# A change to a kernel

A Trainium2 kernel in raw Bass. Each change is traced through the code before it is run; then its result is given, and at the end why.

## The inputs

From the reference program:

~~~python
D_MODEL = 1024
BATCH = 1
SEQ = 256
DEPTH = 2
GRID_W = 64
CTX_LEN = 256
N_MIXERS = 2
N_HYENA = (DEPTH + N_MIXERS - 1) // N_MIXERS
N_MLSTM = DEPTH // N_MIXERS
N_SUB = 3
N_MOD = 3 * N_SUB
D_FF = 2816
NORM_EPS = 1e-6
POS_BASE = 10000.0
HY_ORDER = 2
HY_SHORT = 3
HY_EMB = 33
HY_BANDS = (HY_EMB - 1) // 2
HY_FILT_HIDDEN = 64
HY_DECAY_SLOW = -math.log(1e-2) / 1.5
HY_DECAY_FAST = -math.log(1e-2) / 0.3
ML_INNER = 2 * D_MODEL
ML_HEADS = 4
ML_HEAD_DIM = ML_INNER // ML_HEADS
ML_QKV_BLOCK = 4
ML_CONV = 3
ML_CHUNK = 64
ML_NORM_EPS = 1e-5
ML_FGATE_BIAS_LO = 3.0
ML_FGATE_BIAS_HI = 6.0
kernel_name = 'hyena_mlstm_macaron_dit'
~~~

The reference program's inputs, by name, type and shape:

~~~text
x: float32 [1, 256, 1024]
c: float32 [1, 1024]
ctx: float32 [1, 256, 1024]
c_ctx: float32 [1024]
ada_w: float32 [2, 1024, 9216]
ada_b: float32 [2, 9216]
norm_g: float32 [2, 3, 1024]
final_g: float32 [1024]
ffn_w_in: float32 [2, 2, 1024, 5632]
ffn_w_out: float32 [2, 2, 2816, 1024]
hy_w_in: float32 [1, 1024, 3072]
hy_b_in: float32 [1, 3072]
hy_conv_w: float32 [1, 3, 3072]
hy_conv_b: float32 [1, 3072]
hy_f_w1: float32 [1, 33, 64]
hy_f_b1: float32 [1, 64]
hy_f_w2: float32 [1, 64, 64]
hy_f_b2: float32 [1, 64]
hy_f_w3: float32 [1, 64, 4096]
hy_f_b3: float32 [1, 4096]
hy_f_freq: float32 [1, 2, 64]
hy_log_decay: float32 [1, 2, 2, 1024]
hy_skip: float32 [1, 2, 1024]
hy_w_out: float32 [1, 1024, 1024]
hy_b_out: float32 [1, 1024]
ml_w_up: float32 [1, 1024, 4096]
ml_conv_w: float32 [1, 3, 2048]
ml_conv_b: float32 [1, 2048]
ml_w_q: float32 [1, 512, 4, 4]
ml_w_k: float32 [1, 512, 4, 4]
ml_w_v: float32 [1, 512, 4, 4]
ml_w_gate: float32 [1, 6144, 16]
ml_b_gate: float32 [1, 16]
ml_norm_g: float32 [1, 2048]
ml_skip: float32 [1, 2048]
ml_w_down: float32 [1, 2048, 1024]
~~~

## The kernel

This version passes the check below. Parts that the changes do not touch are left out, as marked.

~~~python
import math
from contextlib import ExitStack
import numpy as np
import concourse.bass as bass
from concourse import mybir
F32 = mybir.dt.float32
F32R = mybir.dt.float32r
ALU = mybir.AluOpType
ACT = mybir.ActivationFunctionType
P = 128
D = 1024
KT = D // P
# ... lines 13 to 38 left out
def column_places():
    at, n = {}, 0
    for name, k in (("norm_g", 48), ("final_g", 8), ("hy_b_in", 24), ("hy_conv_w", 72), ("hy_conv_b", 24),
                    ("hy_skip", 16), ("hy_b_out", 8), ("ml_conv_w", 48), ("ml_conv_b", 16), ("ml_norm_g", 16),
                    ("ml_skip", 16), ("ada_b", 144), ("cond", 16), ("f_freq", 2), ("f_b1", 1), ("f_b2", 1),
                    ("b_gate", 4), ("mean_w", 1), ("eps_norm", 1), ("eps_ml", 1), ("eps_filt", 1),
                    ("neg_t", 2), ("tap_mask", 2), ("one", 1), ("cond_sel", 2), ("gate_sel", 16), ("warm", 1)):
# ... lines 46 to 48 left out
def build(nc, dram):
    at, n_vec = column_places()
    with ExitStack() as ctx:
# ... lines 52 to 57 left out
        def over(name, shape, offset, dt=F32):
            return nc.alloc_sbuf_tensor_at(name, shape, dt, offset=offset)
# ... lines 60 to 72 left out
        scr_at = place[0]
        scratch = fixed("scratch", [P, 24, TOK])
        tmp_at = place[0]
        place[0] += 8192
        kst_at = place[0]
        place[0] += 32768
        vec = fixed("vec", [P, n_vec])
        mods = fixed("mods", [P, 144, 2])
        mod_cols = mods[:].rearrange("p a b -> p (a b)")
        coef_a = fixed("coef_a", [P, NSUB, KT, 2])
        coef_g = fixed("coef_g", [P, NSUB, KT, 2])
        ident = fixed("ident", [P, P])
        ones = fixed("ones", [P, P])
        cols4 = fixed("cols4", [P, 2, 4])
        cond_pad = fixed("cond_pad", [P, KT, 32])
        rnorm = fixed("rnorm", [P, 2, KT])
        assert place[0] <= nc.sbuf_usable_end, place[0] - nc.sbuf_usable_end
        def col(name, i=0, n=1):
            return vec[:, at[name] + i:at[name] + i + n]
        hidden = scratch
        silu_g = over("silu_g", [P, 2, TOK], tmp_at)
        ada_part = over("ada_part", [P, 512], tmp_at + 4096)
        cond_bc = over("cond_bc", [P, 2, D], ada_at)
        ada_w = over("ada_w", [P, 2, D], ada_at + 8192)
        ada_prod = over("ada_prod", [P, D], scr_at + FT * TOK * 4)
        nrm = scr_at + 32768
        tn = over("tn", [P, 4, TOK], nrm)
        sq = over("sq", [P, 2, TOK], nrm + 8192)
        diag = over("diag", [P, 4, P], nrm + 12288)
        sq_sum = over("sq_sum", [P, TOK], nrm + 14336)
        w3aug = over("w3aug", [P, 2, 2, 512], scr_at)
        edecay = over("edecay", [P, 2, 2, 512], scr_at + 8192)
        fsd = over("fsd", [P, 2, 2, 512], scr_at + 16384)
        dft_f = over("dft_f", [P, 2, 2, P], scr_at + 24576)
        pos = over("pos", [P, KT, LAT], scr_at + 32768)
        window = over("window", [P, 2, 2, 512], w_lo_at + 4 * BLK)
        fmlp = over("fmlp", [P, 4, 256], act_at)
        fk = over("fk", [P, 2, 2, 512], act_at + 4096)
        hsq = over("hsq", [P, 3, 2, TOK], act_at + 12288)
        fsq = over("fsq", [P, 2, 2, 512], act_at + 24576)
        fk3 = over("fk3", [P, 2, 2, 512], scr_at)
        fsq3 = over("fsq3", [P, 2, 2, 512], scr_at + 8192)
        fsmall = over("fsmall", [P, 384], tmp_at)
        ada_in = [ada_raw[:, 0], ada_raw[:, 1], over("ada_in2", [P, 4, 512], w_hi_at + 4 * BLK)[:],
                  over("ada_in3", [P, 4, 512], kst_at + 16384)[:], over("ada_in4", [P, 4, 512], kst_at + 24576)[:]]
        kst = over("kst", [P, 2, 4, D], kst_at)
        hyp = scratch
        pad = over("pad", [P, 2, 2, 258], tmp_at)
        dft_h = over("dft_h", [P, 2, 2, P], act_at + 24576)
        dft_i = over("dft_i", [P, 2, 2, 256], act_at + 28672)
        zt = over("zt", [P, 2, 2, 512], act_at)
        zf = over("zf", [P, 2, 4, 512], act_at + 8192)
        pwa = over("pwa", [P, 2, 512], tmp_at)
        gb = over("gb", [P, KT, 2], tmp_at + 6144)
        pwb = over("pwb", [P, 2, 512], tmp_at + 4096)
        wg4 = over("wg4", [P, 3, IT, 4, 16], kst_at)
        w4 = over("w4", [P, 3, IT, 4], kst_at + 24576)
        v_tok = over("v_tok", [P, 4, INNER], kst_at)
        score = over("score", [P, HEADS, 2, TOK], scr_at)
        xs = over("xs", [P, IT, LAT], scr_at + 16384)
        xc_head = over("xc_head", [P, HT, TOK], scr_at + 32768)
        q_head = over("q_head", [P, HT, LAT], scr_at + 40960)
        xc = over("xc", [P, 2, TOK], scr_at + 45056)
        bd = over("bd", [P, 2, HT, 3, P], ada_at)
        zs = over("zs", [P, IT, LAT], scr_at + 32768)
        row_i = over("row_i", [P, 2, TOK], tmp_at)
        row_f = over("row_f", [P, 2, TOK], tmp_at + 4096)
        row_c = over("row_c", [P, 2, TOK], ada_at)
        row_d = over("row_d", [P, 2, TOK], ada_at + 4096)
        row_e = over("row_e", [P, 2, TOK], ada_at + 8192)
        row_g = over("row_g", [P, 2, TOK], ada_at + 12288)
        gsum = over("gsum", [P, TOK], ada_at + 12288)
        mask = over("mask", [P, 2, P], ada_at + 14336)
        pd = [over("pd0", [P, 2, TOK], tmp_at), over("pd1", [P, 2, TOK], ada_at + 4096)]
        w_comb = over("w_comb", [P, IT, 2, 16], tmp_at + 4160)
        ht = [over(f"ht{j}", [P, KT, TOK], act_at + 16384 * j)[:, :, 0:CTX] for j in range(2)]
        pt = over("pt", [P, 2, 4, P], tmp_at + 4096)
        acols = cond_pad[:].rearrange("p k c -> p (k c)")
        ym = over("ym", [P, IT, LAT], scr_at)
        out_sb = over("out_sb", [P, KT, LAT], scr_at)
# ... lines 153 to 161 left out
        ada_used, ada_evac, ada_cols, ada_mods = sem("ada_used"), sem("ada_evac"), sem("ada_cols"), sem("ada_mods")
# ... lines 163 to 174 left out
        f_pe, f_act, f_dve = sem("filter_pe"), sem("filter_act"), sem("filter_dve")
# ... lines 176 to 181 left out
        bd_loaded = [sem("bd_loaded0"), sem("bd_loaded1")]
        xm_ready, xc_step, xc_ready, xs_done = sem("xm_ready"), sem("xc_step"), sem("xc_ready"), sem("xs_done")
        m_done, m_evac, q_done, q_evac = sem("m_done"), sem("m_evac"), sem("q_done"), sem("q_evac")
        v_done, v_evac, gates_out = sem("v_done"), sem("v_evac"), sem("gates_out")
        sc_done, sc_evac, z_evac = sem("sc_done"), sem("sc_evac"), sem("z_evac")
        sel_done, row_act, row_dve = sem("sel_done"), sem("row_act"), sem("row_dve")
        rcol_done, rcol_ready, bc_done, a_dve, a_exp = (
            sem("rcol_done"), sem("rcol_ready"), sem("bc_done"), sem("a_dve"), sem("a_exp"))
        pt_done, pt_evac, pv_done, pv_evac, stat_done = (
            sem("pt_done"), sem("pt_evac"), sem("pv_done"), sem("pv_evac"), sem("stat_done"))
        hn_norm = sem("hn_norm")
        hn_std, hn_ready, hnt_done, ym_step, ym_ready = (
            sem("hn_std"), sem("hn_ready"), sem("hnt_done"), sem("ym_step"), sem("ym_ready"))
        out_ready = sem("out_ready")
        IN_BEFORE = [0, 11, 15, 26, 37, 45]
        OUT_BLOCKS = [G_FFN[0] + 22, G_HYOUT, G_FFN[1] + 22, G_FFN[2] + 22, G_MLDN, G_FFN[3] + 22]
        OUT_N = [NFO, 4, NFO, NFO, 8, NFO]
        NORM_BLOCKS = [0] + [g + n for g, n in zip(OUT_BLOCKS, OUT_N)]
        def ss_col(n, t, w):
            return ps[:, t:t + w, 0] if n else ps[:, 0, t:t + w]
        def spectrum_banks(u, part):
            return ((6, 7), (4, 0) if u == 3 else (2, 3))[part]
        def rb_bank(n):
            return 6 if n else 4
        def inv_bank(st):
            return 0 if st == 7 else 4
        SKIP_BANKS = (5, 7, 4, 6)
        ROW = {s: i + 1 for i, s in enumerate(
            ("zero", "gsum0", "gsum1", "i0", "f0", "i1", "f1", "abs", "lf", "cum0", "cum1", "cum2", "cum3", "g",
             "max0", "max1", "max2", "max3", "m"))}
        PE_F = {s: i + 1 for i, s in enumerate(
            ["mlp0", "mlp1", "taps0_0", "taps0_1",
             "taps1_0", "im0", "re0", "taps1_1", "sums0",
             "taps2_0", "im1", "re1", "taps2_1", "sums1",
             "taps3_0", "im2", "re2", "taps3_1", "sums2",
             "sums3", "im3", "re3"])}
# ... lines 218 to 232 stand in the diff
        block = ctx.enter_context(nc.Block())
        @block.sync
        def _(sp):
            def load_w(g, i=0):
                if g >= 2:
                    sp.wait_ge(w_lo_done, g - 1 + 2 * i)
                src = dram["w_stream"][g] if isinstance(i, int) else \
                    dram["w_stream"][bass.ds(g + 2 * i, 1)].rearrange("a p n -> (a p) n")
                sp.dma_start(w_raw[:, g % 2, :], src).then_inc(w_loaded[g % 2], 16)
            def load_pairs(g, n):
                with sp.Fori(0, n) as i:
                    load_w(g, i)
                    load_w(g + 1, i)
            sp.dma_start(fsmall[:], dram["fsmall"]).then_inc(s_mlp, 16)
            sp.dma_start(vec[:], dram["vec"]).then_inc(s_mlp, 16)
            def filter_unit(u):
                if u >= 2:
                    sp.wait_ge(f_pe, PE_F[f"taps{u - 2}_1"])
                    sp.wait_ge(f_act, ACT_F[f"window{u - 2}_1"])
                sp.dma_start(w3aug[0:FILT + 1, u % 2], dram["w3aug"][u]).then_inc(s_w3[u], 16)
                sp.dma_start(edecay[:, u % 2].rearrange("p d c -> p (d c)"),
                             dram["log_decay"][u].to_broadcast([P, 1024])).then_inc(s_decay[u], 16)
            filter_unit(0)
            sp.dma_start(dft_f[:], dram["dft_f"]).then_inc(s_fdft, 16)
            filter_unit(1)
            sp.dma_start(ones[:], dram["ones"]).then_inc(s_const, 16)
            sp.dma_start(ident[:], dram["ident"]).then_inc(s_const, 16)
            filter_unit(2)
            sp.dma_start(h[:], dram["tokens"]).then_inc(s_tok, 16)
            sp.dma_start(pos[:], dram["pos"]).then_inc(s_pos, 16)
            filter_unit(3)
            load_w(0)
            load_w(1)
            load_pairs(2, 22)
            load_w(46)
            sp.wait_ge(w_used, G_HYOUT)
# ... lines 269 to 298 left out
        def _(pool):
# ... lines 300 to 331 left out
        def _(act):
# ... lines 333 to 339 left out
            def squares(n, cols):
                act.activation(col("warm"), col("one"), ACT.Sqrt)
# ... lines 342 to 354 left out
            def root(n, cols):
                w = (cols.stop - cols.start) // P
                act.wait_ge(ss_done, n + 1)
                act.activation(cols4[:, 0, 0:w], ss_col(n, 0, w), ACT.Sqrt, bias=col("eps_norm")).then_inc(std_ready, 1)
            def affine(n, cols):
                if n == 0:
                    act.wait_ge(ada_mods, 2)
# ... lines 362 to 370 left out
            def ffn_in(f, cols, first_out):
# ... lines 372 to 384 left out
                if f > 0:
                    act.activation(col("warm"), col("one"), ACT.Silu)
                step(0)
                if f == 0:
                    spectrum_odd(3, 1)
                    spectrum_odd(3, 0)
                    act.activation(rnorm[:].rearrange("p o c -> p (o c)"), ps[:, 5, 16:32], ACT.Sqrt,
                                   bias=col("eps_filt")).then_inc(f_act, 1)
# ... lines 393 to 426 left out
            act.activation(cond_pad[:, :, 0:2], col("cond", 0, 16).rearrange("p (k c) -> p k c", c=2),
                           ACT.Silu).then_inc(cond_ready, 1)
            def sine(stage):
                act.wait_ge(f_dve, DVE_F[f"arg{stage}_6"])
# ... lines 431 to 433 left out
                e = edecay[:, u % 2]
                act.activation(e, e, ACT.Exp).then_inc(f_act, 1)
            def windows(u, t):
                act.wait_ge(f_act, ACT_F[f"decay{u}"])
                if u > 0:
                    act.wait_ge(f_dve, DVE_F[f"taps{u - 1}_1"])
                for dr in range(2):
                    last = act.activation(window[:, dr, t], edecay[:, u % 2, dr], ACT.Exp, scale=col("neg_t", t))
                last.then_inc(f_act, 1)
            def ada_copy(q):
                act.wait_ge(ada_used, 2 * q + 2)
                if q > 0:
                    act.wait_ge(ada_cols, q)
                act.activation(ada_part[:], ps[:, 4, :], ACT.Copy).then_inc(ada_evac, 1)
            def tap_squares(u):
                act.wait_ge(f_dve, DVE_F[f"taps{u}_1"])
                if u > 0:
                    act.wait_ge(f_pe, PE_F[f"sums{u - 1}"])
                act.activation((fsq3 if u == 3 else fsq)[:], (fk3 if u == 3 else fk)[:], ACT.Square).then_inc(f_act, 1)
            def token_squares(b):
                act.wait_ge(h_ready, 2 * b + 2)
                act.activation(sq[:] if b == 3 else hsq[:, b], h[:, 2 * b:2 * b + 2, :], ACT.Square).then_inc(f_act, 1)
            def spectrum_odd(u, part):
                act.wait_ge(f_pe, PE_F[f"{('re', 'im')[part]}{u}"])
                act.activation(kst[:, u // 2, 2 * part + 1, u % 2 * 512:u % 2 * 512 + 512], ps[:, spectrum_banks(u, part)[1], :],
                               ACT.Copy).then_inc(f_act, 1)
            sine(0)
            sine(1)
            decay(0)
            windows(0, 0)
            windows(0, 1)
            decay(1)
            for u in range(3):
                tap_squares(u)
                if u > 0:
                    decay(u + 1)
# ... lines 470 to 487 stand in the diff
                return lambda b, i: hidden[:, bass.ds(2 * b + 4 * i, 2), cols]
            def ffn(f, n, cols):
                first, rest = out_proj(n, cols, hidden_tiles(cols), lambda e, b: e.wait_ge(in_free, 2 * f + b + 1))
                ffn_in(f, cols, first)
                rest()
                squares(n + 1, cols)
            affine(0, ALLC)
            tap_squares(3)
            act.wait_ge(cond_loaded, 16)
            act.activation(cond_bc[:], cond_bc[:], ACT.Silu).then_inc(cond_rows, 1)
            ffn(0, 0, ALLC)
            affine(1, ALLC)
            def hy_in(j, i=0):
                for t in range(2):
                    tile = 2 * j + t
                    if tile == 0:
                        act.wait_ge(pad_zero, 1)
                    if t == 0:
                        act.wait_ge(w_used, G_HYIN + j + 1 + 2 * i)
                    if j > 0:
                        act.wait_ge(conv_step, 3 * (tile - 1) + 12 * i)
                    act.activation(pad[:, t, :, 1:257],
                                   ps[:, 2 * (j % 2) + t, :].rearrange("p (s n) -> p s n", s=2), ACT.Identity,
                                   bias=vec[:, bass.ds(at["hy_b_in"] + tile + 4 * i, 1)]).then_inc(pad_ready, 1)
                split_w(G_HYIN + j + 2, i)
            hy_in(0)
            hy_in(1)
            with act.Fori(0, 5) as i:
                hy_in(2, i)
                hy_in(3, i)
            for st in range(8):
                act.wait_ge(t_done, st + 1)
                if st >= 2:
                    act.wait_ge(fwd_done, 2 * st - 2)
                act.activation(zt[:, st % 2], ps[:, 6:8, :], ACT.Copy).then_inc(t_evac, 1)
                act.wait_ge(fwd_done, 2 * st + 1)
# ... lines 524 to 594 left out
            act.activation(row_c[R], row_c[R], ACT.Ln, bias=col("one")[R]).then_inc(row_act, 1)
# ... lines 596 to 618 left out
            def deviation(g):
                act.wait_ge(stat_done, 8 * (g + 1))
                act.activation(acols[:, 152 + 4 * g:156 + 4 * g],
                               acols[:, 64 + 8 * g:72 + 8 * g].rearrange("p (a b) -> p a b", b=2)[:, :, 1],
                               ACT.Sqrt, bias=col("eps_ml")).then_inc(hn_std, 1)
# ... lines 624 to 668 left out
        def _(dve):
# ... lines 670 to 684 left out
            def ada_bias(q):
                dve.wait_ge(ada_cols, q + 1)
                b = vec[:, bass.ds(at["ada_b"] + 4 * q, 4)].rearrange("p (a b) -> p a b", b=1)
                dve.tensor_tensor(mods[:, bass.ds(4 * q, 4), :], ps[:, 5, 0:8].rearrange("p (a b) -> p a b", b=2),
                                  b.to_broadcast([P, 4, 2]), ALU.add).then_inc(ada_mods, 1)
# ... lines 690 to 699 left out
            def biased(t, n):
                m = mods[:, t:t + n, :]
                b = col("ada_b", t, n).rearrange("p (a b) -> p a b", b=1).to_broadcast([P, n, 2])
                return dve.tensor_tensor(m, m, b, ALU.add)
            def scales(n):
                if n == 0:
                    dve.wait_ge(ada_mods, ADA_PAIRS)
# ... lines 707 to 710 left out
                g = col("norm_g", 8 * n, 8).rearrange("p (a b) -> p a b", b=1).to_broadcast([P, KT, 2])
                dve.scalar_tensor_tensor(coef_a[:, n], mods[:, 24 * n + 8:24 * n + 16, :], 1.0, g,
                                         ALU.add, ALU.mult).then_inc(coef_a_ready, 1)
# ... lines 714 to 732 left out
            def scaled(n, cols, final=False):
# ... lines 734 to 737 left out
                def lo(k):
                    dve.wait_ge(uhi_ready, 8 * n + k + 1)
                    if n == 0 and k == 4:
                        dve.wait_ge(f_pe, PE_F["sums2"])
                    for c, cd in SEQS:
                        if c.start >= cols.start:
                            last = dve.scalar_tensor_tensor(act_lo[:, k, c], tn[:, k % 4, c],
                                                            mods[:, 24 * n + k, cd:cd + 1],
                                                            act_hi[:, k, c].bitcast(F32), ALU.add, ALU.subtract)
                    last.then_inc(u_ready, 1)
                for k in range(KT):
                    if final:
                        dve.scalar_tensor_tensor(out_sb[:, k, :], h[:, k, cols], col("final_g", k), ps[:, rb, cols],
# ... lines 751 to 763 left out
            def add_squares(n, m, cols):
# ... lines 765 to 767 left out
                dve.tensor_tensor(sq_sum[:, cols], sq[:, 0, cols] if m == 1 else sq_sum[:, cols],
                                  sq[:, m % 2, cols], ALU.add).then_inc(sq_added, 1)
# ... lines 770 to 798 left out
            def out_proj(o, cols):
# ... lines 800 to 818 left out
                def rest(c0=None):
# ... lines 820 to 835 left out
                    for m in range(KT):
                        dve.wait_ge(y_done, 8 * o + m + 1)
                        for c, cd in SEQS:
                            if c.start >= cols.start:
                                last = dve.scalar_tensor_tensor(h[:, m, c], ps[:, m, c], coef_g[:, o, m, cd:cd + 1],
                                                                h[:, m, c], ALU.mult, ALU.add)
# ... lines 842 to 844 left out
                        if m >= 2:
                            add_squares(o + 1, m - 1, cols)
                return first, rest
            def ffn(f, n, cols, c0=0, n_ada=0, between=None):
                first, rest = out_proj(n, cols)
                if n_ada:
                    dve.wait_ge(cond_rows, 1)
                ffn_in(f, cols, first, c0, n_ada, between)
                rest(c0 + 4 * NFI if n_ada == NFI else None)
            dve.memset(cond_pad[:], 0.0).then_inc(cond_zero, 1)
            dve.memset(fmlp[FILT:FILT + 1, 3, :], 1.0).then_inc(f_dve, 1)
            dve.wait_ge(s_mlp, 32)
            two_pi = 2 * math.pi
            c1 = 6.28125
            c2 = float(np.float32(np.round((two_pi - c1) * 2 ** 22) / 2 ** 22))
            c3 = float(np.float32(two_pi - c1 - c2))
            pi32 = float(np.nextafter(np.float32(math.pi), np.float32(0)))
            magic = 1.5 * 2 ** 23
            X, N = fmlp[0:FILT, 0, :], fmlp[0:FILT, 1, :]
            for stage in range(2):
                n = DVE_F[f"arg{stage}_0"] - 1
                dve.wait_ge(f_pe, PE_F[f"mlp{stage}"])
                bias = col("f_b1" if stage == 0 else "f_b2")[0:FILT]
                dve.tensor_scalar(X, ps[0:FILT, 2, 0:256], bias, col("f_freq", stage)[0:FILT],
                                  ALU.add, ALU.mult).then_inc(f_dve, 1)
                dve.wait_ge(f_dve, n + 1)
                dve.tensor_scalar(N, X, 1.0 / two_pi, magic, ALU.mult, ALU.add).then_inc(f_dve, 1)
                dve.wait_ge(f_dve, n + 2)
                dve.tensor_scalar(N, N, magic, None, ALU.subtract).then_inc(f_dve, 1)
                dve.wait_ge(f_dve, n + 3)
                dve.scalar_tensor_tensor(X, N, -c1, X, ALU.mult, ALU.add).then_inc(f_dve, 1)
                dve.wait_ge(f_dve, n + 4)
                dve.scalar_tensor_tensor(X, N, -c2, X, ALU.mult, ALU.add).then_inc(f_dve, 1)
                dve.wait_ge(f_dve, n + 5)
                dve.scalar_tensor_tensor(X, N, -c3, X, ALU.mult, ALU.add).then_inc(f_dve, 1)
                dve.wait_ge(f_dve, n + 6)
                dve.tensor_scalar(X, X, pi32, -pi32, ALU.min, ALU.max).then_inc(f_dve, 1)
            def taps(u, t):
                dve.wait_ge(f_act, ACT_F[f"window{u}_{t}"])
                dve.wait_ge(f_pe, PE_F[f"taps{u}_{1 if u == 3 else t}"])
                k = fk3 if u == 3 else fk
                dve.tensor_tensor(k[:, 0, t], ps[:, 2 * t, :], window[:, 0, t], ALU.mult)
                dve.scalar_tensor_tensor(k[:, 1, t], ps[:, 2 * t + 1, :], col("tap_mask", t), window[:, 1, t],
                                         ALU.mult, ALU.mult).then_inc(f_dve, 1)
            def sum_diff(u):
                dve.wait_ge(f_dve, DVE_F[f"taps{u}_1"])
                if u > 0:
                    dve.wait_ge(f_pe, PE_F[f"re{u - 1}"])
                k = fk3 if u == 3 else fk
                dve.tensor_tensor(fsd[:, 1], k[:, 0], k[:, 1], ALU.subtract).then_inc(f_dve, 1)
                dve.tensor_tensor(fsd[:, 0], k[:, 0], k[:, 1], ALU.add).then_inc(f_dve, 1)
            def spectrum_out(u, part):
                dve.wait_ge(f_act, ACT_F[f"{('re', 'im')[part]}{u}"])
                even = ps[:, spectrum_banks(u, part)[0], :]
                k = kst[:, u // 2, 2 * part:2 * part + 2, u % 2 * 512:u % 2 * 512 + 512]
                dve.tensor_tensor(k[:, 0], even, k[:, 1], ALU.add)
                dve.tensor_tensor(k[:, 1], even, k[:, 1], ALU.subtract).then_inc(f_dve, 1)
            def add_taps(u):
                dve.wait_ge(f_act, ACT_F[f"squares{u}"])
                q = fsq3 if u == 3 else fsq
                dve.tensor_tensor(q[:, 0], q[:, 0], q[:, 1], ALU.add).then_inc(f_dve, 1)
                dve.wait_ge(f_dve, DVE_F[f"half{u}"])
                dve.tensor_tensor(q[:, 0, 0], q[:, 0, 0], q[:, 0, 1], ALU.add).then_inc(f_dve, 1)
            def add_token_squares(b):
                dve.wait_ge(f_act, ACT_F[f"hsq{b}"])
                dve.tensor_tensor(hsq[:, b - 1], hsq[:, b - 1], sq[:] if b == 3 else hsq[:, b], ALU.add).then_inc(f_dve, 1)
            taps(0, 0)
            taps(0, 1)
            for u in range(3):
                sum_diff(u)
# ... lines 915 to 934 stand in the diff
            scales(0)
            taps(3, 1)
            scaled(0, ALLC)
            split_w(1)
            sum_diff(3)
            add_taps(3)
            def fold_filter_norm():
                spectrum_out(3, 1)
                spectrum_out(3, 0)
                dve.wait_ge(f_act, ACT_F["std"])
                rn = rnorm[:].rearrange("p o c -> p (o c)")
                dve.tensor_tensor(col("hy_skip", 0, 16), col("hy_skip", 0, 16), rn, ALU.mult).then_inc(f_dve, 1)
                dve.reciprocal(rn, rn).then_inc(f_dve, 1)
                dve.wait_ge(f_dve, DVE_F["rstd"])
                for first in (at["hy_conv_w"], at["hy_conv_w"] + 24, at["hy_conv_w"] + 48, at["hy_conv_b"]):
                    w = vec[:, first + 8:first + 24]
                    last = dve.tensor_tensor(w, w, rn, ALU.mult)
                last.then_inc(f_dve, 1)
            ffn(0, 0, ALLC, c0=0, n_ada=NFI, between=fold_filter_norm)
            norm(1, ALLC)
            split_w(G_HYIN + 1)
            dve.memset(pad[:], 0.0).then_inc(pad_zero, 1)
            def conv(dst, t, w0, wn, b0, tile, i, per, step_sem):
                def c(first):
                    return vec[:, bass.ds(first + tile + per * i, 1)]
                n = 3 * tile + 3 * per * i
                dve.tensor_scalar(dst, pad[:, t, :, 1:257], c(w0 + wn), c(b0), ALU.mult, ALU.add).then_inc(step_sem, 1)
                dve.wait_ge(step_sem, n + 1)
                dve.scalar_tensor_tensor(dst, pad[:, t, :, 0:256], c(w0), dst, ALU.mult, ALU.add).then_inc(step_sem, 1)
                dve.wait_ge(step_sem, n + 2)
                dve.scalar_tensor_tensor(dst, pad[:, t, :, 2:258], c(w0 + 2 * wn), dst,
                                         ALU.mult, ALU.add).then_inc(step_sem, 1)
            def hy_in(j, i=0):
                for t in range(2):
                    tile = 2 * j + t
                    dve.wait_ge(pad_ready, tile + 1 + 4 * i)
# ... lines 971 to 980 left out
            dve.wait_ge(f_dve, DVE_F["folded"])
            hy_in(0)
            for u in range(4):
                dve.wait_ge(k_skip, u + 1)
                k = kst[:, u // 2, 0:2, u % 2 * 512:u % 2 * 512 + 512]
                dve.tensor_tensor(k, k, ps[:, SKIP_BANKS[u], :].rearrange("p (a n) -> p a n", a=1).to_broadcast([P, 2, 512]),
                                  ALU.add).then_inc(k_folded, 1)
            gates(1)
            dve.wait_ge(coef_g_ready, 2)
            b_out = col("hy_b_out", 0, 8).rearrange("p (a b) -> p a b", b=1).to_broadcast([P, KT, 2])
            own(dve.tensor_tensor(gb[:], coef_g[:, 1], b_out, ALU.mult))
            dve.wait_ge(hy_step, steps[0])
            for m in range(KT):
                for c, cd in SEQS:
                    ins = dve.tensor_scalar(h[:, m, c], h[:, m, c], gb[:, m, cd:cd + 1], None, ALU.add)
# ... lines 996 to 1002 left out
            def butterfly(st):
# ... lines 1004 to 1006 left out
                dve.tensor_tensor(z[:, :, 0], ps[:, 0:2, :], z[:, :, 1], ALU.add)
                dve.tensor_tensor(z[:, :, 1], ps[:, 0:2, :], z[:, :, 1], ALU.subtract).then_inc(fwd_evac, 1)
            def pointwise(st):
# ... lines 1010 to 1025 left out
                dve.tensor_tensor(zi, zi, pwb[:], ALU.add).then_inc(pw_done, 1)
# ... lines 1027 to 1050 left out
            def gate_weights():
# ... lines 1052 to 1057 left out
                for kind in range(3):
                    ins = dve.tensor_tensor(wg4[:, kind, :, 0:2], wg4[:, kind, :, 0:2], wg4[:, kind, :, 2:4], ALU.add)
                ins.then_inc(comb_step, 1)
                dve.wait_ge(comb_step, 2)
                for kind in range(3):
                    ins = dve.tensor_tensor(wg4[:, kind, :, 0], wg4[:, kind, :, 0], wg4[:, kind, :, 1], ALU.add)
                ins.then_inc(comb_step, 1)
                dve.wait_ge(comb_step, 3)
                dve.tensor_tensor(w_comb[:, :, 0], wg4[:, 0, :, 0], wg4[:, 1, :, 0], ALU.add)
# ... lines 1067 to 1072 left out
            for j in range(8):
# ... lines 1074 to 1084 left out
                for t in range(2):
                    tile = 2 * j + t
                    dve.wait_ge(xc_ready, tile + 1)
                    dve.tensor_scalar(xs[:, tile, :], xc_head[:, tile % HT, LATC], col("ml_skip", tile), None,
# ... lines 1089 to 1097 left out
            for dr in range(2):
                dve.tensor_scalar(row_i[R, dr], ps[R, 4 + 2 * dr, :], col("b_gate", 2 * dr)[R], None,
                                  ALU.add).then_inc(row_dve, 1)
                dve.tensor_scalar(row_f[R, dr], ps[R, 5 + 2 * dr, :], col("b_gate", 2 * dr + 1)[R], None,
                                  ALU.add).then_inc(row_dve, 1)
# ... lines 1103 to 1121 left out
            scans(row_d, row_f, None, ALU.add, ("cum0", "cum1", "cum2", "cum3"))
# ... lines 1123 to 1128 left out
            dve.tensor_tensor(row_d[R], row_d[R], row_e[R], ALU.add).then_inc(row_dve, 1)
# ... lines 1130 to 1147 left out
            def gate_heads(g, halves):
                dve.wait_ge(z_evac, 8)
                for half in halves:
                    c0 = 8 * g + 4 * half
                    for ct in range(c0, c0 + 4):
                        dve.wait_ge(hnt_done, (ct | 1) + 1)
                        dve.scalar_tensor_tensor(ym[:, ct, :], ps[:, 2 + ct // 2 % 4, ct % 2 * 256:ct % 2 * 256 + 256],
                                                 col("ml_norm_g", ct), xs[:, ct, :], ALU.mult, ALU.add).then_inc(ym_step, 1)
                    dve.wait_ge(ym_step, c0 + 4)
                    dve.tensor_tensor(ym[:, c0:c0 + 4], ym[:, c0:c0 + 4], zs[:, c0:c0 + 4], ALU.mult).then_inc(ym_ready, 1)
            for it in range(8):
# ... lines 1159 to 1174 left out
                dve.tensor_tensor(qn[:, 1:2], qn[:, 1:2], qn_b, ALU.add).then_inc(a_dve, 1)
# ... lines 1176 to 1184 left out
                dve.scalar_tensor_tensor(p[:, 0, :], p[:, 1, :], rd[:, 1:2], p[:, 0, :], ALU.mult, ALU.add).then_inc(a_dve, 1)
# ... lines 1186 to 1205 left out
        def _(pe):
            def keep_warm(bank, n):
                for _ in range(n):
                    mm = pe.matmul(ps[0:32, bank, 0:256], cond_pad[:, 0, :],
                                   cond_pad[:].rearrange("p k c -> p (k c)"), start=True, stop=True)
                return mm
# ... lines 1212 to 1251 left out
                    for k in range(KT):
                        mm = pe.matmul(ps[:, 2 + t, cols], wl[1][:, k, c[t]], act_hi[:, k, cols],
                                       start=False, stop=k == KT - 1)
                mm.then_inc(w_used, 1)
            def ada_half(q, s):
                if s == 0 and (not isinstance(q, int) or q > 0):
                    pe.wait_ge(ada_evac, q)
                j = 2 * q + s
                pe.wait_ge(ada_loaded[j % 5], 16 * (j // 5 + 1))
                for k in range(4):
                    mm = pe.matmul(ps[32 * k:32 * k + 32, 4, :], cond_pad[:, 4 * s + k, :], ada_in[j % 5][:, k, :],
                                   start=s == 0, stop=s == 1)
                mm.then_inc(ada_used, 1)
            def ada_pair(q):
                ada_half(q, 0)
                ada_half(q, 1)
            def ada_turn(q):
                pe.wait_ge(ada_evac, q + 1)
                if not isinstance(q, int) or q > 0:
                    pe.wait_ge(ada_mods, q)
                for t in range(4):
                    mm = pe.matmul(ps[:, 5, 2 * t:2 * t + 2], ada_part[:, t * P:t * P + P], col("cond_sel", 0, 2),
                                   start=True, stop=True)
                mm.then_inc(ada_cols, 1)
            def square_sums(n, cols):
                w = (cols.stop - cols.start) // P
                def column(t, x, start):
                    c = slice(cols.start + t * P, cols.start + t * P + P)
                    return pe.matmul(ss_col(n, t, 1), x[:, c], col("mean_w"), start=start, stop=not start)
                for t in range(w):
                    if w == 4 and t == 0:
                        pe.wait_ge(sq_half, n)
                    elif t == w - 2:
                        pe.wait_ge(sq_ready, 8 * n)
                    column(t, sq[:, 1], True)
                pe.wait_ge(sq_added, 6 * n)
                for t in range(w):
# ... lines 1289 to 1299 stand in the diff
                w = (cols.stop - cols.start) // P
                pe.matmul(ps[:, rb_bank(n), cols], ones[:], diag[:, 0:w, :], start=True, stop=True).then_inc(rb_ready, 1)
            def skip_rows(u):
                if u == 0:
                    pe.wait_ge(f_dve, DVE_F["skip"])
                for ct in range(4):
                    mm = pe.matmul(ps[:, SKIP_BANKS[u], ct * P:ct * P + P],
                                   col("hy_skip", 4 * u + ct).to_broadcast([P, P]), ident[:], start=True, stop=True)
                mm.then_inc(k_skip, 1)
            def chain(n, cols):
                pe.wait_ge(h_ready, 8 * n + 6)
                if n == 1:
                    keep_warm(5, 1).then_inc(w_used, 1)
                    skip_rows(0)
                else:
                    keep_warm(5, 3).then_inc(w_used, 1)
                square_sums(n, cols)
                if n == 1:
                    skip_rows(1)
                else:
                    keep_warm(7, 2)
                rms_rows(n, cols)
                if n == 1:
                    skip_rows(2)
                else:
                    keep_warm(7, 2)
            def ffn_in(f, n, cols):
                g0 = G_FFN[f]
                def step(p, i=0):
                    pe.wait_ge(silu_done, NFI * f + p + i)
                    if p == 1 and f == 0:
                        pe.wait_ge(f_act, ACT_F["im3"])
                    in_block(g0 + 2 * p, i, 0, cols)
                    pe.wait_ge(mul_done, NFI * f + p + i)
                    in_block(g0 + 2 * p + 1, i, 2, cols, frees=p == NFI - 1)
                in_pair(g0, cols, n)
                if f == 0:
                    pe.wait_ge(ada_mods, 4)
                    sums(3)
# ... lines 1339 to 1344 left out
            def out_proj(o, cols, between=None):
                g0, nb = OUT_BLOCKS[o], OUT_N[o]
                f = {0: 0, 2: 1, 3: 2, 5: 3}.get(o)
                if o == 0:
                    pe.wait_ge(f_act, ACT_F["std"])
# ... lines 1350 to 1399 left out
            keep_warm(7, 1)
            pe.wait_ge(s_mlp, 32)
            pe.matmul(ps[0:FILT, 2, 0:256], fsmall[0:EMB, 0:FILT], fsmall[0:EMB, FILT:FILT + 256],
                      start=True, stop=True).then_inc(f_pe, 1)
            keep_warm(7, 8)
            pe.wait_ge(f_act, ACT_F["sin0"])
            pe.matmul(ps[0:FILT, 2, 0:256], fsmall[0:FILT, FILT + 256:FILT + 320], fmlp[0:FILT, 2, :],
                      start=True, stop=True).then_inc(f_pe, 1)
            def taps(u, t):
                if u == 0:
                    pe.wait_ge(f_act, ACT_F["sin1"])
                elif t == 0:
                    pe.wait_ge(f_dve, DVE_F[f"taps{u - 1}_0"])
                else:
                    pe.wait_ge(f_dve, DVE_F[f"im{u - 1}"])
                pe.wait_ge(s_w3[u], 16)
                for dr in range(2):
                    mm = pe.matmul(ps[:, 2 * t + dr, :], fmlp[0:FILT + 1, 3, t * P:t * P + P],
                                   w3aug[0:FILT + 1, u % 2, dr], start=True, stop=True)
                mm.then_inc(f_pe, 1)
            def spectrum(u, part):
                pe.wait_ge(f_dve, DVE_F[("sum", "diff")[part] + str(u)])
                if u == 0:
                    pe.wait_ge(s_fdft, 16)
                for t in range(2):
                    mm = pe.matmul(ps[:, spectrum_banks(u, part)[t], :], dft_f[:, part, t, :], fsd[:, part, t], start=True, stop=True)
                mm.then_inc(f_pe, 1)
            def sums(u):
                pe.wait_ge(f_dve, DVE_F[f"all{u}"])
                for ct in range(4):
                    c = 16 + 4 * u + ct
                    mm = pe.matmul(ps[:, 5, c:c + 1], (fsq3 if u == 3 else fsq)[:, 0, 0, ct * P:ct * P + P], col("one"),
                                   start=True, stop=True)
                mm.then_inc(f_pe, 1)
            keep_warm(7, 8)
            taps(0, 0)
            taps(0, 1)
            for u in range(3):
# ... lines 1438 to 1455 stand in the diff
                if j >= 2:
                    pe.wait_ge(pad_ready, 2 * j - 2 + 4 * i)
                in_block(G_HYIN + j, i, 2 * (j % 2), ALLC)
            in_pair(G_HYIN, ALLC, 1)
            skip_rows(3)
            with pe.Fori(0, 5) as i:
                hy_in(2, i)
                hy_in(3, i)
            def turn(st):
                o, s, c = st // 4, st // 2 % 2, st % 2
                if o == 0:
                    pe.wait_ge(conv_step, 24)
                else:
                    pe.wait_ge(z_done, st - 3)
                if st > 0:
                    pe.wait_ge(t_evac, st)
                else:
                    pe.wait_ge(k_folded, 4)
                for t in range(2):
                    for ct in range(4):
                        n = slice(s * 256 + t, s * 256 + 256, 2)
                        mm = pe.transpose(ps[:, 6 + t, ct * P:ct * P + P], hyp[:, 4 * c + ct, n], ident[:])
                mm.then_inc(t_done, 1)
            def forward(st):
                pe.wait_ge(t_evac, st + 1)
                if st == 0:
                    pe.wait_ge(s_dft, 32)
                for t in (1, 0):
                    if st > 0 and t == 0:
                        pe.wait_ge(fwd_evac, st)
                    for part in range(2):
                        mm = pe.matmul(ps[:, 2 * t + part, :], dft_h[:, part, t, :], zt[:, st % 2, t, :],
                                       start=True, stop=True)
                    mm.then_inc(fwd_done, 1)
            def inverse(st):
                pe.wait_ge(pw_done, st + 1)
# ... lines 1492 to 1572 left out
            for r in (2, 3, 0, 1):
                if r == 0:
                    pe.wait_ge(sc_evac, HEADS)
                mm = pe.matmul(ps[R, 4 + r, :], col("gate_sel", 4 * r, 4), gsum[:], start=True, stop=True)
# ... lines 1577 to 1689 left out
def lay_out(x, c, ctx, c_ctx, ada_w, ada_b, norm_g, final_g, ffn_w_in, ffn_w_out, hy_w_in, hy_b_in, hy_conv_w,
# ... lines 1691 to 1739 left out
    vec[:, at["mean_w"]] = 1.0 / D
# ... lines 1741 to 1746 left out
    vec[:, at["one"]] = 1.0
# ... lines 1748 to 1789 left out
~~~

## The check

Each version is built for the chip and then run in the instruction-level simulator with its race detector on. The run must end, and the outputs must be finite and agree with the reference within bounds. A version can fail by a data race, a semaphore race, a deadlock, NaN or inf, wrong values, a read of memory that it has not written, or a refusal by the build. The simulator fills memory that was never written with NaN and refuses most reads of bytes that still belong to an earlier tile.

## Change 1, to the kernel above

~~~diff
--- before.py
+++ after.py
@@ -218,15 +218,15 @@
         ACT_F = {s: i + 1 for i, s in enumerate(
             ["sin0", "sin1", "decay0", "window0_0", "window0_1", "decay1",
              "squares0", "window1_0", "im0", "window1_1", "re0",
-             "squares1", "decay2", "window2_0", "im1", "window2_1", "re1",
-             "squares2", "decay3", "window3_0", "im2", "window3_1", "re2", "hsq0", "hsq1", "hsq2",
-             "hsq3", "squares3", "im3", "re3", "std"])}
+             "squares1", "decay2", "window2_0", "im1", "window2_1", "re1", "hsq0", "hsq1", "hsq2",
+             "squares2", "decay3", "window3_0", "hsq3", "im2", "window3_1", "re2",
+             "squares3", "im3", "re3", "std"])}
         DVE_F = {s: i + 1 for i, s in enumerate(
             ["ones_row"] + [f"arg{g}_{k}" for g in range(2) for k in range(7)]
             + ["taps0_0", "taps0_1", "diff0", "sum0", "half0", "all0", "im0",
                "taps1_0", "re0", "taps1_1", "diff1", "sum1", "half1", "all1", "im1",
-               "taps2_0", "re1", "taps2_1", "diff2", "sum2", "half2", "all2", "im2",
-               "taps3_0", "hadd0", "hadd1", "re2", "taps3_1", "diff3", "sum3", "half3", "all3", "im3",
+               "taps2_0", "re1", "taps2_1", "diff2", "sum2", "half2", "all2", "taps3_0", "hadd0", "im2",
+               "hadd1", "hadd2", "re2", "taps3_1", "diff3", "sum3", "half3", "all3", "im3",
                "re3", "skip", "rstd", "folded"])}
         A_STEPS = 9
         R = slice(0, HEADS)
@@ -470,18 +470,19 @@
                 windows(u + 1, 0)
                 if u == 2:
                     ada_copy(2)
+                    token_squares(3)
                 spectrum_odd(u, 1)
                 windows(u + 1, 1)
                 spectrum_odd(u, 0)
+                if u == 1:
+                    token_squares(0)
+                    token_squares(1)
+                    token_squares(2)
                 if u < 2:
                     ada_copy(u)
-            act.activation(col("warm"), col("one"), ACT.Sqrt)
-            token_squares(0)
-            token_squares(1)
-            token_squares(2)
-            token_squares(3)
             split_w(0)
             ada_copy(3)
+            act.activation(col("warm"), col("one"), ACT.Sqrt)
             root(0, ALLC)
             split_w(1)
             def hidden_tiles(cols):
@@ -915,20 +916,25 @@
                 if u > 0:
                     ada_bias(u - 1)
                 add_taps(u)
-                spectrum_out(u, 1)
-                if u == 2:
+                if u == 1:
                     dve.wait_ge(s_tok, 16)
                     dve.wait_ge(s_pos, 16)
                     for m in range(KT):
                         dve.tensor_tensor(h[:, m, LATC], h[:, m, LATC], pos[:, m, :], ALU.add).then_inc(h_ready, 1)
-                taps(u + 1, 0)
                 if u == 2:
+                    taps(3, 0)
                     add_token_squares(1)
+                    spectrum_out(2, 1)
                     add_token_squares(3)
-                spectrum_out(u, 0)
-                if u < 2:
+                    dve.wait_ge(f_dve, DVE_F["hadd1"])
+                    dve.tensor_tensor(hsq[:, 0], hsq[:, 0], hsq[:, 2], ALU.add).then_inc(f_dve, 1)
+                    ada_bias(2)
+                    spectrum_out(2, 0)
+                else:
+                    spectrum_out(u, 1)
+                    taps(u + 1, 0)
+                    spectrum_out(u, 0)
                     taps(u + 1, 1)
-            ada_bias(2)
             split_w(0)
             rms_diag(0, ALLC)
             ada_bias(3)
@@ -1289,11 +1295,11 @@
                     mm = column(t, sq_sum, False)
                 mm.then_inc(ss_done, 1)
             def token_square_sums():
-                pe.wait_ge(f_dve, DVE_F["hadd1"])
+                pe.wait_ge(f_dve, DVE_F["hadd2"])
                 for t in range(4):
-                    for i in range(4):
-                        mm = pe.matmul(ss_col(0, t, 1), hsq[:, i // 2 * 2, i % 2, t * P:t * P + P], col("mean_w"),
-                                       start=i == 0, stop=i == 3)
+                    for i in range(2):
+                        mm = pe.matmul(ss_col(0, t, 1), hsq[:, 0, i, t * P:t * P + P], col("mean_w"),
+                                       start=i == 0, stop=i == 1)
                 mm.then_inc(ss_done, 1)
             def rms_rows(n, cols):
                 pe.wait_ge(diag_ready, n + 1)
@@ -1438,18 +1444,21 @@
                 taps(u + 1, 0)
                 spectrum(u, 1)
                 spectrum(u, 0)
-                taps(u + 1, 1)
                 if u < 2:
+                    taps(u + 1, 1)
                     ada_pair(u)
-                sums(u)
+                    sums(u)
                 ada_turn(u)
                 if u > 0:
                     ada_pair(u + 1)
             token_square_sums()
             ada_turn(3)
+            taps(3, 1)
             pe.wait_ge(s_const, 32)
             rms_rows(0, ALLC)
-            keep_warm(7, 3)
+            pe.wait_ge(ada_mods, 4)
+            sums(2)
+            keep_warm(7, 1)
             ffn_in(0, 0, ALLC)
             out_proj(0, ALLC)
             def hy_in(j, i=0):
~~~

### Trace

1. The diff, hunk by hunk.
 - Name lists: `ACT_F` moves hsq0..hsq2 to after re1 and hsq3 to after window3_0. `DVE_F` moves taps3_0 and hadd0 ahead of im2 and adds hadd2. `PE_F` is not touched.
 - ACT: `token_squares(0..2)` move into trip u=1 and `token_squares(3)` into u=2. The Sqrt warm-up moves to after `ada_copy(3)`. Buffers: `hsq`, `sq`.
 - DVE: the `h` plus `pos` adds move to u=1. At u=2 the order becomes taps(3,0), hadd0, im2, hadd1, a new `hsq[:, 0]` sum (hadd2), `ada_bias(2)`, re2.
 - PE `token_square_sums`: waits hadd2 and runs two matmuls per column into bank 0.
 - PE loop: at u=2 `taps(3, 1)` and `sums(2)` leave the loop. `taps(3, 1)` now follows `ada_turn(3)`, and `sums(2)` follows `rms_rows` behind `ada_mods` 4.

2. Does the ACT name list match the new ACT program?
 - u=1: squares1, decay2, window2_0, im1, window2_1, re1, hsq0, hsq1, hsq2.
 - u=2: squares2, decay3, window3_0, `ada_copy(2)` (which increments `ada_evac`, not `f_act`), hsq3, im2, window3_1, re2.
 Both runs agree with the list name for name.

3. DVE counts in the new list: ones_row 1, args 2 to 15, taps0_0 16, taps0_1 17, diff0 18, sum0 19, half0 20, all0 21, im0 22, taps1_0 23, re0 24, taps1_1 25, diff1 26, sum1 27, half1 28, all1 29, im1 30, taps2_0 31, re1 32, taps2_1 33, diff2 34, sum2 35, half2 36, all2 37, taps3_0 38, hadd0 39, im2 40, hadd1 41, hadd2 42, re2 43, taps3_1 44. The u=2 branch issues taps(3,0), hadd, im2, hadd, the new sum, re2; each increments `f_dve` once. `ada_bias(2)` increments only `ada_mods`. Names and program agree.

4. PE counts: mlp0 1, mlp1 2, taps0_0 3, taps0_1 4, taps1_0 5, im0 6, re0 7, taps1_1 8, sums0 9, taps2_0 10, im1 11, re1 12, taps2_1 13, sums1 14, taps3_0 15, im2 16, re2 17, taps3_1 18, sums2 19. The new PE program still runs taps3_0, im2, re2, taps3_1, sums2 in that order, so the unedited list remains numerically right.

5. Trips u=0 and u=1 on PE and DVE.
 PE taps(1,0) waits taps0_0 (16). Then im0 waits diff0, re0 waits sum0, taps(1,1) waits im0 (22). DVE reaches 22 through `spectrum_out(0,1)` before any wait on taps1_1. At its taps(1,0) the index expression gives t = 0, so it waits `f_pe` 5, already issued. The trip completes.
 At u=1, taps(2,0) on DVE likewise waits `f_pe` 10, and taps(2,1) waits 13, which PE reaches after im1 (30). The order closes for both trips.

6. Can the earlier `h` add at u=1 wait on something too late? SP issues `filter_unit(2)`, then tokens, then `pos`, ahead of `filter_unit(3)`. `filter_unit(2)` waits only on taps0_1 and window0_1, both from the start. So `s_tok` and `s_pos` arrive. ACT `token_squares(b)` waits `h_ready` 2b+2, up to 6 for b=2 and 8 for b=3, from eight increments in that add loop. Closed.

7. Do the moved squares overwrite live bytes? `hsq` is at act_at+12288, with 3 × 2 × TOK × 4 bytes; with TOK 512 it ends at 24576, where `fsq` starts, and `fk` ends at 12288. `sq` begins at nrm+8192, past `pos` (8 × 256 × 4 = 8192 bytes with LAT 256). None of these meets another.

8. Trip u=2 on DVE.
 diff2 and sum2 take `f_dve` to 35, `ada_bias(1)` follows, and `add_taps(2)` takes it to 37. The next call is `taps(3, 0)`. Its unchanged body waits
 `dve.wait_ge(f_pe, PE_F[f"taps{u}_{1 if u == 3 else t}"])`.
 For u=3 the index is 1 whatever t is, so this call waits for taps3_1, that is `f_pe` ≥ 18. Can PE reach 18 while `f_dve` stands at 37?

9. Trip u=2 on PE.
 taps(3,0) waits taps2_0 (31): `f_pe` 15. spectrum(2,1) waits diff2 (34): 16. spectrum(2,0) waits sum2 (35): 17. The `if u < 2` skips taps(3,1) and sums(2).
 `ada_turn(2)` waits `ada_evac` 3 and `ada_mods` 2; ACT `ada_copy(2)` and DVE `ada_bias(1)` supply them. `ada_pair(3)` runs. None of these increments `f_pe`.
 Then `token_square_sums` stops at `pe.wait_ge(f_dve, DVE_F["hadd2"])`, 42. DVE is at 37, held at its wait for 18, and hadd2 comes later in its program. PE holds 17 and will not issue taps(3,1) until 42.

10. Could another increment lift `f_pe` to 18? Every `f_pe` increment is on PE, and the next is taps(3,1) itself, behind that wait. Could `f_dve` be raised elsewhere? Every increment is on DVE, which is stopped. The Trainium skill's overview page says each engine has its own instruction stream and engines synchronise only through semaphores, so a wait at the head of a stream is not passed over.

11. A second cycle exists independent of the first. PE taps(3,1) takes the else branch and waits `DVE_F["im2"]`, now 40. DVE im2 comes after taps3_0 (38), which waits taps3_1. Before the change im2 preceded taps3_0 on DVE, and PE ran taps(3,1) inside the loop, so the odd index was harmless: DVE delivered im2, PE issued taps3_1, then DVE went on.

12. The rest, briefly. `sums(2)` behind `ada_mods` 4 protects bank 5 from `ada_bias(3)` readers. The new hadd2 waits hadd1, which covers its read of `hsq[:, 2]`; hadd0 precedes hadd1. `scaled` still waits sums2 at k=4, and PE would reach it after `rms_rows`. ACT would stall in `root` on `ss_done` 1, a consequence of step 9. `split_w` and `rms_diag` bodies are left out, but DVE never reaches them.

13. Nothing found on the printed lines before this point races: fresh banks 2 and 3 for im2 follow diff2, hence taps2_1. The deadlock is certain on every schedule: DVE at `f_pe` ≥ 18 with 17 delivered, PE at `f_dve` ≥ 42 with 37 delivered. The forecast is that the run will stop with these two engines waiting on each other.

Verdict before the run: it deadlocks (chance of passing: 2 in 100).

### Result

The version deadlocked.

~~~text
DeadlockException: Deadlock detected!
simulate(): machine quiescent with 51 timeline(s) still parked — deadlock:
  core 0 I-1870: parked on SemWait { wait: SyncWait { sync_type: semaphore, id: 161, ant_name: Some("filter_pe"), wait_mode: sem_ge_imm, wait_value: Some(18), wait_reg: None }, receive_overhead_ns: 7 }
  core 0 I-4390: parked on SemWait { wait: SyncWait { sync_type: semaphore, id: 163, ant_name: Some("filter_dve"), wait_mode: sem_ge_imm, wait_value: Some(42), wait_reg: None }, receive_overhead_ns: 29 }
[cut]
~~~

## Trying a fix

Steps 8 to 11 found it: `filter_pe` 18 and `filter_dve` 42. A repair must wait per `t`, yet `fk3[:, 1, 0]` covers `w3aug` buffer 1, which PE's `taps(3, 1)` still reads. Storing taps t-first keeps `taps(3, 0)` inside dead buffer 0. The message is cut.

~~~diff
--- before.py
+++ after.py
@@ -883,8 +883,8 @@
             def taps(u, t):
                 dve.wait_ge(f_act, ACT_F[f"window{u}_{t}"])
-                dve.wait_ge(f_pe, PE_F[f"taps{u}_{1 if u == 3 else t}"])
+                dve.wait_ge(f_pe, PE_F[f"taps{u}_{t}"])
                 k = fk3 if u == 3 else fk
-                dve.tensor_tensor(k[:, 0, t], ps[:, 2 * t, :], window[:, 0, t], ALU.mult)
-                dve.scalar_tensor_tensor(k[:, 1, t], ps[:, 2 * t + 1, :], col("tap_mask", t), window[:, 1, t],
+                dve.tensor_tensor(k[:, t, 0], ps[:, 2 * t, :], window[:, 0, t], ALU.mult)
+                dve.scalar_tensor_tensor(k[:, t, 1], ps[:, 2 * t + 1, :], col("tap_mask", t), window[:, 1, t],
                                          ALU.mult, ALU.mult).then_inc(f_dve, 1)
             def sum_diff(u):
@@ -893,6 +893,6 @@
                     dve.wait_ge(f_pe, PE_F[f"re{u - 1}"])
                 k = fk3 if u == 3 else fk
-                dve.tensor_tensor(fsd[:, 1], k[:, 0], k[:, 1], ALU.subtract).then_inc(f_dve, 1)
-                dve.tensor_tensor(fsd[:, 0], k[:, 0], k[:, 1], ALU.add).then_inc(f_dve, 1)
+                dve.tensor_tensor(fsd[:, 1], k[:, :, 0], k[:, :, 1], ALU.subtract).then_inc(f_dve, 1)
+                dve.tensor_tensor(fsd[:, 0], k[:, :, 0], k[:, :, 1], ALU.add).then_inc(f_dve, 1)
             def spectrum_out(u, part):
                 dve.wait_ge(f_act, ACT_F[f"{('re', 'im')[part]}{u}"])
~~~

`taps(3, 0)` now needs `f_pe` 15, so `f_dve` passes 38, im2 reaches 40 and hadd2 reaches 42; PE then issues taps3_1. The early write stays in the first 4096 bytes, whose reader taps2_1 is count 13. `sum_diff` reads strided halves, and the squares are summed over all four slices, so only their order changes. No count or space changes. The left-out split and norm bodies, never reached before, are the remaining risk. Chance of passing: 85 in 100.

The patched version passed the check.

The run confirms that the stop is gone and outputs stay in bounds; the patched version was not run on a chip. It cures the fault, keeps the reordering and adds no wait. `fk` changes layout too; neither hunk group ran alone. Three details: "must wait per `t`" holds only while the new order is kept, since going back to the old order would also end the stop; "covers `w3aug` buffer 1" is too wide, as `fk3[:, 1, 0]` takes bytes 4096 to 6143, its dr=0 half; "never reached before" fails for ACT, which calls `split_w(0)` straight after re2.

## Why change 1 failed

The rule comes from the code: a wait must not stand ahead of an increment that its own producer needs first. Before the change PE ran `taps(3, 1)` inside the loop, after im2, and DVE issued im2 before `taps(3, 0)`, so the index 1 only delayed DVE.

A chip would hang too (not run): the Trainium skill's page on hangs names unsatisfiable semaphore waits as a usual cause.

The trace in hindsight. The forecast of a deadlock was right. Steps 8 and 9 decided it and hold. Step 11's "A second cycle exists independent of the first" needs a limit. The second loop is real: without PE's wait for hadd2, `taps(3, 1)` would still wait for im2. It is not a separate fault, since both loops pass through DVE's wait for taps3_1 in `taps(3, 0)`. The patched version keeps PE's wait for im2 and has no such cycle. The trace did not set down why the index was 1, namely the overlap of `fk3` with `w3aug` slot 1. Step 12's remark that ACT stalls in `root` rests in part on the left-out body of `split_w`, and the printed message does not settle it.

To carry over. When a change moves a producer on one engine, list every wait on its count, including those in helpers the diff leaves alone, and check that none precedes what the producer now waits for. Before lowering such a wait, find what it guards, which here was an overlapping buffer.
